# Column-halved up-projection products and GELU for the last chunks of the expert scan

A Trainium2 kernel in raw Bass, reviewed for correctness before it was run.

## The reference

~~~python
import jax, jax.numpy as jnp
from jax import lax
import numpy as np
D_MODEL = 1024
BATCH = 1
SEQ = 512
DEPTH = 2
CHUNK = 64
D_MIX = D_MODEL
D_CONV = D_MIX // 2
D_POOL = D_MIX - D_CONV
CONV_HEADS = 8
CONV_WIDTH = 31
POOL_WINDOWS = (2, 4, 8, 16)
N_POOL_GROUPS = len(POOL_WINDOWS)
POOL_GROUP = D_POOL // N_POOL_GROUPS
D_IN = 2 * D_CONV + D_POOL
PEER_HEADS = 8
N_KEYS = 128
N_EXPERTS = N_KEYS * N_KEYS
D_KEY = 256
D_HALF = D_KEY // 2
PEER_TOPK = 16
PEER_BLOCK = 128
EPS = 1e-6
kernel_name = "hybrid_conv_pool_peer_encoder"
def rmsnorm(x, g):
    xf = x.astype(jnp.float32)
    y = xf * lax.rsqrt(jnp.mean(xf * xf, axis=-1, keepdims=True) + EPS)
    return (y * g.astype(jnp.float32)).astype(x.dtype)
def modulate(h, shift, scale):
    return h * (1 + scale[:, None, :]) + shift[:, None, :]
def conv_mixer(z_val, z_gate, w_dw, b_dw, ln_g, ln_b):
    u = z_val * jax.nn.sigmoid(z_gate)
    y = lax.conv_general_dilated(
        u, w_dw[:, None, :], window_strides=(1,),
        padding=[(CONV_WIDTH - 1, 0)],
        dimension_numbers=("NWC", "WIO", "NWC"),
        feature_group_count=D_CONV) + b_dw
    yf = y.astype(jnp.float32)
    mu = jnp.mean(yf, axis=-1, keepdims=True)
    var = jnp.mean(jnp.square(yf - mu), axis=-1, keepdims=True)
    yn = (yf - mu) * lax.rsqrt(var + EPS) * ln_g.astype(jnp.float32) + ln_b.astype(jnp.float32)
    return jax.nn.silu(yn).astype(z_val.dtype)
def pool_mixer(z, w_grp, b_grp, scale):
    B, S, _ = z.shape
    zf = z.astype(jnp.float32)
    cs = jnp.cumsum(zf, axis=1)
    t1 = jnp.arange(1, S + 1, dtype=jnp.float32)[None, :, None]
    outs = []
    for g, w in enumerate(POOL_WINDOWS):
        sl = slice(g * POOL_GROUP, (g + 1) * POOL_GROUP)
        csg = cs[:, :, sl]
        lagged = jnp.pad(csg, ((0, 0), (w, 0), (0, 0)))[:, :S]
        cnt = jnp.minimum(t1, float(w))
        outs.append((csg - lagged) / cnt - zf[:, :, sl])
    p = jnp.concatenate(outs, axis=-1).astype(z.dtype).reshape(B, S, N_POOL_GROUPS, POOL_GROUP)
    y = jnp.einsum("bsgc,gcd->bsgd", p, w_grp) + b_grp
    return y.reshape(B, S, D_POOL) * scale
def peer(h, w_q, sub_keys, u_tab, v_tab):
    B, S, D = h.shape
    T = B * S
    hf = h.reshape(T, D)
    q = (hf @ w_q).reshape(T, PEER_HEADS, 2, D_HALF)
    s = jnp.einsum("thpd,hpkd->thpk", q, sub_keys).astype(jnp.float32)
    top_v, top_i = lax.top_k(s, PEER_TOPK)
    comb = (top_v[:, :, 0, :, None] + top_v[:, :, 1, None, :]).reshape(
        T, PEER_HEADS, PEER_TOPK * PEER_TOPK)
    best_v, best_j = lax.top_k(comb, PEER_TOPK)
    i1 = jnp.take_along_axis(top_i[:, :, 0], best_j // PEER_TOPK, axis=-1)
    i2 = jnp.take_along_axis(top_i[:, :, 1], best_j % PEER_TOPK, axis=-1)
    idx = (i1 * N_KEYS + i2).astype(jnp.int32)
    gate = jax.nn.softmax(best_v, axis=-1).astype(h.dtype)
    M = PEER_HEADS * PEER_TOPK
    nb = T // PEER_BLOCK
    xs = hf.reshape(nb, PEER_BLOCK, D)
    ids = idx.reshape(nb, PEER_BLOCK, M)
    gs = gate.reshape(nb, PEER_BLOCK, M)
    def block(args):
        xb, ib, gb = args
        a = jnp.einsum("tmd,td->tm", u_tab[ib], xb)
        wgt = gb * jax.nn.gelu(a, approximate=False)
        return jnp.einsum("tm,tmd->td", wgt, v_tab[ib])
    y = lax.map(block, (xs, ids, gs))
    return y.reshape(B, S, D)
def setup_inputs(seed: int = 0) -> dict:
    key = jax.random.key(seed)
    ks = jax.random.split(key, 24)
    f32 = jnp.float32
    D = D_MODEL
    def nrm(k, shape, scale):
        return jax.random.normal(k, shape, f32) * scale
    return {
        "x": nrm(ks[0], (BATCH, SEQ, D), 1.0),
        "c": nrm(ks[1], (BATCH, D), 1.0),
        "w_ada": nrm(ks[2], (DEPTH, D, 6 * D), 0.5 * D ** -0.5),
        "b_ada": nrm(ks[3], (DEPTH, 6 * D), 0.02),
        "norm1_g": 1.0 + nrm(ks[4], (DEPTH, D), 0.05),
        "norm2_g": 1.0 + nrm(ks[5], (DEPTH, D), 0.05),
        "w_in": nrm(ks[6], (DEPTH, D, D_IN), D ** -0.5),
        "w_out": nrm(ks[7], (DEPTH, D_MIX, D), D_MIX ** -0.5),
        "conv_w": nrm(ks[8], (DEPTH, CONV_WIDTH, D_CONV), CONV_WIDTH ** -0.5),
        "conv_b": nrm(ks[9], (DEPTH, D_CONV), 0.02),
        "conv_ln_g": 1.0 + nrm(ks[10], (DEPTH, D_CONV), 0.05),
        "conv_ln_b": nrm(ks[11], (DEPTH, D_CONV), 0.02),
        "pool_w": nrm(ks[12], (DEPTH, N_POOL_GROUPS, POOL_GROUP, POOL_GROUP), POOL_GROUP ** -0.5),
        "pool_b": nrm(ks[13], (DEPTH, N_POOL_GROUPS, POOL_GROUP), 0.02),
        "pool_scale": 1.0 + nrm(ks[14], (DEPTH, D_POOL), 0.1),
        "peer_wq": nrm(ks[15], (DEPTH, D, PEER_HEADS * D_KEY), D ** -0.5),
        "peer_keys": nrm(ks[16], (DEPTH, PEER_HEADS, 2, N_KEYS, D_HALF), D_HALF ** -0.5),
        "peer_u": nrm(ks[17], (DEPTH, N_EXPERTS, D), D ** -0.5),
        "peer_v": nrm(ks[18], (DEPTH, N_EXPERTS, D), (PEER_HEADS * PEER_TOPK) ** -0.5),
        "final_g": 1.0 + nrm(ks[19], (D,), 0.05),
    }
def reference(x, c, w_ada, b_ada, norm1_g, norm2_g, w_in, w_out, conv_w, conv_b,
              conv_ln_g, conv_ln_b, pool_w, pool_b, pool_scale, peer_wq, peer_keys,
              peer_u, peer_v, final_g):
    cond = jax.nn.silu(c)
    for l in range(DEPTH):
        mod = cond @ w_ada[l] + b_ada[l]
        sh1, sc1, g1, sh2, sc2, g2 = jnp.split(mod, 6, axis=-1)
        h = modulate(rmsnorm(x, norm1_g[l]), sh1, sc1)
        z = h @ w_in[l]
        ya = conv_mixer(z[..., :D_CONV], z[..., D_CONV:2 * D_CONV],
                        conv_w[l], conv_b[l], conv_ln_g[l], conv_ln_b[l])
        yb = pool_mixer(z[..., 2 * D_CONV:], pool_w[l], pool_b[l], pool_scale[l])
        mix = jnp.concatenate([ya, yb], axis=-1) @ w_out[l]
        x = x + g1[:, None, :] * mix
        h = modulate(rmsnorm(x, norm2_g[l]), sh2, sc2)
        x = x + g2[:, None, :] * peer(h, peer_wq[l], peer_keys[l], peer_u[l], peer_v[l])
    return rmsnorm(x, final_g)
_drawn_inputs = setup_inputs
def setup_inputs(seed=0):
    import zlib
    import numpy as np
    out = dict(_drawn_inputs(seed))
    spreads = {}
    factors = {'norm1_g': 3.355,
     'norm2_g': 8.0,
     'conv_b': 8.0,
     'conv_ln_g': 5.498,
     'conv_ln_b': 8.0,
     'pool_b': 8.0,
     'peer_wq': 2.858,
     'peer_keys': 2.828,
     'peer_u': 3.158,
     'peer_v': 2.842}
    for name, (base, spread) in spreads.items():
        noise = np.random.default_rng([zlib.crc32(name.encode()), seed]).standard_normal(out[name].shape)
        drawn = base * np.exp(spread * noise) if base else spread * noise
        out[name] = __import__('jax').numpy.asarray(drawn.astype(out[name].dtype))
    for name, factor in factors.items():
        out[name] = (out[name] * factor).astype(out[name].dtype)
    return out
~~~

## The kernel before

This version passed the check below.

Parts that the change does not touch are left out, as marked.

~~~python
from contextlib import ExitStack
import concourse.bass as bass
from concourse import mybir
ALU = mybir.AluOpType
ACT = mybir.ActivationFunctionType
AX_X = mybir.AxisListType.X
F32 = mybir.dt.float32
F32R = mybir.dt.float32r
F16 = mybir.dt.float16
U32 = mybir.dt.uint32
I32 = mybir.dt.int32
P = 128
LOWEST = -3.4028234e38
GATE_UP = 16384.0
COL_NORM1, COL_NORM2, COL_BADA = 0, 8, 16
COL_CONVB, COL_LNG, COL_LNB, COL_POOLB, COL_POOLS, COL_CONVW = 64, 68, 72, 76, 80, 84
def hybrid_encoder(nc, x_in, c_in, ada_t, win_t, wout_t, wq_t, u_t, v_t, keys_in, poolw_in, small_in,
                   finalg_in, ident_in, out):
    DEPTH, N_ADA = ada_t.shape[0], ada_t.shape[1]
    D = ada_t.shape[3]
    KC = D // P
    LAST = DEPTH - 1
    T = x_in.shape[2]
    N_WIN, N_WOUT, N_WQ, N_U, N_V = (w.shape[1] for w in (win_t, wout_t, wq_t, u_t, v_t))
    CONV = N_WIN // 3
    TAPS = 31
    WINDOWS = (2, 4, 8, 16)
    HEADS, TOPK = N_WQ // 2, 16
    SEGS = 2 * HEADS
    TT = T // P
    EPS = 1e-6
    RING = 4
    SHARED = 4
    PE_TAPS = TAPS + SHARED
    OWN_LOW = N_WIN + 2
    SUM_LAG = 3
    ADDED = 5
    TAPS_PER_LOW = 6
    GATED_AT = {18: 1, 34: 2, 50: 3}
    BEGUN = 2
    EARLY_LATER = 4
    LATER_SLOTS = 4
    UPAD, ZPAD = TAPS - 1, max(WINDOWS)
# ... lines 44 to 48 left out
    CHUNKS = base
    ROUNDS = CHUNKS // RING
    NEXT_SLOTS = 8
    NEXT_FROM = 3
    NEXT_ROUNDS = (N_ADA - NEXT_SLOTS) // RING
    ADA_FIRST = 2 * KC
    LATER = N_ADA - ADA_FIRST
    ADA_EARLY = 2
    RETRIEVING = 14 * N_U // 32
    EXTRA = 16
    TG = T - P
    TD = TG - EXTRA
    PICKS = HEADS * TOPK
    GROUPS = P // EXTRA
    EXTRA_TURNS = PICKS // GROUPS
    TURNS = EXTRA_TURNS + PICKS
    ROWS = 4
    EARLY_ROWS = 12
    FETCHED = TURNS - EARLY_ROWS
    TOK = 8
    GTOK = 64
    GBLOCKS = TG // GTOK
    EARLY, LATE = RETRIEVING + 2 * RING, TG // TOK
    G_OF = [(GBLOCKS + 1) // 2, GBLOCKS // 2]
    EARLY_FROM = 12
    FULL_FROM = EARLY_FROM + EARLY_ROWS
    CELLS_AHEAD = 5
    assert ROWS == RING and EARLY_ROWS <= N_U - EARLY - LATE
    assert RING * (FULL_FROM - 1) + 5 * (N_V // RING - FULL_FROM) == FETCHED
    GCH = GTOK // TOK
    PER_BANK = 512 // P
    ga_dram = nc.dram_tensor("ga_scratch", [N_U, P, T], F32, kind="Internal").ap()
    g_dram = nc.dram_tensor("g_scratch", [GBLOCKS, P, N_U, GTOK], F32, kind="Internal").ap()
    ctx = ExitStack()
    with ctx:
        def sb(name, shape, dt=F32):
            return ctx.enter_context(nc.sbuf_tensor(name, shape, dt))
        def sem(name):
            return ctx.enter_context(nc.semaphore(name))
# ... lines 88 to 138 left out
        v_rows = v_t.rearrange("l e p d -> (l e p) d")
        ga_cells = ga_dram.rearrange("e p t -> (e p t)").unsqueeze(1)
        u_flat, z_flat = (t[:, :, :].rearrange("p c t -> p (c t)") for t in (u_pad, z_pad))
        own_rows = [u_flat[:, 0:D], u_flat[:, D:2 * D], z_flat[:, 0:D], part(24, 2)]
# ... lines 143 to 171 left out
        hot1 = hb[:, 2 * TOK * P:6 * TOK * P].rearrange("p (b j q i) -> p b j q i", b=2, j=TOK, q=2)
        bank = ctx.enter_context(nc.psum_tensor("bank", [P, 8, 512], F32))
        tile_landed = [sem(f"tile_landed{s}") for s in range(RING)]
        tile_used = [sem(f"tile_used{s}") for s in range(RING)]
        x_landed, const_landed, cond_landed = sem("x_landed"), sem("const_landed"), sem("cond_landed")
        small_landed, poolw_landed, keys_landed = sem("small_landed"), sem("poolw_landed"), sem("keys_landed")
        consts_made, cond_ready = sem("consts_made"), sem("cond_ready")
        x_new = sem("x_new")
        squared, summed, var_ready, root_ready = sem("squared"), sem("summed"), sem("var_ready"), sem("root_ready")
        roots_made, spread, down_done = sem("roots_made"), sem("spread"), sem("down_done")
        scaled, h_ready = sem("scaled"), sem("h_ready")
        dve_step, act_step, pool_step = sem("dve_step"), sem("act_step"), sem("pool_step")
        coef_ready = sem("coef_ready")
        ada_landed = [sem(f"ada_landed{s}") for s in range(RING)]
        ada_used = [sem(f"ada_used{s}") for s in range(RING)]
        next_landed = [sem(f"next_landed{s}") for s in range(NEXT_SLOTS)]
        next_used = [sem(f"next_used{s}") for s in range(NEXT_SLOTS)]
        later_landed = [sem(f"later_landed{s}") for s in range(LATER_SLOTS)]
        later_used = [sem(f"later_used{s}") for s in range(LATER_SLOTS)]
        sig_ready, u_ready, z_ready = sem("sig_ready"), sem("u_ready"), sem("z_ready")
        pads_zeroed, pooled_ready, pool_product = sem("pads_zeroed"), sem("pooled_ready"), sem("pool_product")
        conv_ready, centered, ln_squared, normed = sem("conv_ready"), sem("centered"), sem("ln_squared"), sem("normed")
        ln_summed = sem("ln_summed")
        taps_made, conv_last, conv_part, last_ready = sem("taps_made"), sem("conv_last"), sem("conv_part"), sem("last_ready")
        mix_a_ready = sem("mix_a_ready")
        hi_ready_h, lo_ready_h = sem("hi_ready_h"), sem("lo_ready_h")
        q_ready, score_product, score_ready = sem("q_ready"), sem("score_product"), sem("score_ready")
        split_hi, chunk_done, gelu_done = sem("split_hi"), sem("chunk_done"), sem("gelu_done")
        ga_stored = [sem(f"ga_stored{s}") for s in range(RING)]
        retrieved, exp_done, gate_ready = sem("retrieved"), sem("exp_done"), sem("gate_ready")
        turned = sem("turned")
        hot_ready, gate_product, gate_copied = sem("hot_ready"), sem("gate_product"), sem("gate_copied")
        g_stored = [sem(f"g_stored{b}") for b in range(2)]
        ga_landed = [sem(f"ga_landed{s}") for s in range(RING)]
        g_landed = [sem(f"g_landed{s}") for s in range(2)]
        w_step, v_high, w_ready = sem("w_step"), sem("v_high"), sem("w_ready")
        own_ready, own_spread, early_landed = sem("own_ready"), sem("own_spread"), sem("early_landed")
        early_cells = [sem(f"early_cells{n}") for n in range(EARLY_ROWS // ROWS)]
        early_weighed, early_used = sem("early_weighed"), sem("early_used")
        cells_landed = [sem(f"cells_landed{n}") for n in range(ROWS)]
        rows_landed = [sem(f"rows_landed{n}") for n in range(ROWS)]
        rows_used, own_done = sem("rows_used"), sem("own_done")
        own_weighed = sem("own_weighed")
        square_added = sem("square_added")
        taps_begun, pool_bias_ready = sem("taps_begun"), sem("pool_bias_ready")
        out_ready, out_stored = sem("out_ready"), sem("out_stored")
        ROOTS = 3
        def wait_landed(eng, l, first, n):
            eng.wait_ge(tile_landed[n % RING], 16 * ROUNDS * l + 16 * first + 16 * (n // RING) + 16)
        def wait_hi(eng, l, first, n):
            eng.wait_ge(split_hi, CHUNKS * l + RING * first + (n + 1))
        def wait_lo(eng, l, first, n):
            eng.wait_ge(tile_used[n % RING], ROUNDS * l + first + (n // RING) + 2)
        def wait_product(eng, l, first, n):
            eng.wait_ge(chunk_done, CHUNKS * l + RING * first + (n + 3))
        def settle(eng):
            eng.nop(nofuse=True)
        block = ctx.enter_context(nc.Block())
        @block.sync
        def _(sp):
            sp.dma_start(x[:, :, :], x_in).then_inc(x_landed, 16)
# ... lines 233 to 235 left out
            with sp.Fori(0, ADA_FIRST // RING) as r:
                for s in range(RING):
                    sp.wait_ge(ada_used[s], r + 1)
                    sp.dma_start(ada[:, s, :], ada_t[0, RING * r + s]).then_inc(ada_landed[s], 16)
            def load_tile(l, src, i, first, n):
                sp.wait_ge(tile_used[n % RING], ROUNDS * l + first + (n // RING + 1))
                sp.dma_start(ring[:, n % RING, :], src[l, i]).then_inc(tile_landed[n % RING], 16)
            def load_later(n):
                sp.wait_ge(later_used[n % LATER_SLOTS], n // LATER_SLOTS + 1)
                sp.dma_start(later(n), ada_t[0, ADA_FIRST + n]).then_inc(later_landed[n % LATER_SLOTS], 16)
            with sp.Fori(0, DEPTH) as l:
# ... lines 247 to 299 left out
                up_rounds(NEXT_FROM + NEXT_ROUNDS, N_U // RING)
                def load_back(first, n):
                    c, slot = RING * first + n, n % RING
                    sp.wait_ge(w_ready, N_V * l + RING * first + (n + 1))
                    if n % 2:
                        pair = n // 2 % 2
                        sp.dma_start(g_in[:, pair, :, :], g_dram[:, :, bass.ds(RING * first + (n - 1), 2), :]
                                     .rearrange("b p c t -> p b (c t)")).then_inc(g_landed[pair], 16)
                    sp.dma_start(ga_in[:, slot, :], ga_dram[c][:, 0:TG]).then_inc(ga_landed[slot], 16)
                load_tile(l, v_t, 0, 0, stages["v"])
                for b in range(2):
                    sp.wait_ge(g_stored[b], 16 * G_OF[b] * l + 16 * G_OF[b] + 16)
                for s in range(RING):
                    sp.wait_ge(ga_stored[s], 16 * (N_U // RING) * l + 16 * (N_U // RING - 2) + 16)
                for n in range(RING):
                    load_back(0, n)
                for s in range(1, RING):
                    load_tile(l, v_t, s, 0, stages["v"] + s)
                for s in range(RING):
                    sp.wait_ge(ga_stored[s], 16 * (N_U // RING) * l + 16 * (N_U // RING) + 16)
                settle(sp)
                with sp.Fori(0, N_V // RING - 1) as r:
# ... lines 322 to 329 left out
        def _(pe):
            for s in range(RING):
                pe.nop().then_inc(tile_used[s], 1)
            pe.nop().then_inc(chunk_done, 2)
            pe.nop().then_inc(gate_product, 2)
            pe.wait_ge(const_landed, 32)
# ... lines 336 to 338 left out
            def sum_square(n_norm, k):
                pe.wait_ge(squared, KC * n_norm + (k + 1))
                mm = sums(sq, k, k, KC - 1)
                if k == KC - 1:
                    mm.then_inc(summed, 1)
            def spread_roots(n_root):
                pe.wait_ge(roots_made, n_root + 1)
                for a in range(TT):
                    root_a = norm_tmp[:, 1, 2 * TT + a:2 * TT + a + 1]
                    mm = pe.matmul(bank[:, 1, a * P:(a + 1) * P], root_a.to_broadcast([P, P]), ident[:, :],
                                   start=True, stop=True)
                mm.then_inc(spread, 1)
            def first_two(l, stage, order, h_base):
                for n in range(2):
# ... lines 353 to 362 left out
                for n in range(2):
                    for i, k in enumerate(order):
                        if n == 0:
                            pe.wait_ge(lo_ready_h, 3 * KC * l + h_base + (i + 1))
                        mm = pe.matmul(bank[:, 2 + n, :], w_hi[:, n, k * P:(k + 1) * P], h_lo[:, k, :],
                                       start=False, stop=(i == KC - 1))
                    mm.then_inc(chunk_done, 1)
            IN_ORDER = list(range(KC))
            def pool_half(l, n):
# ... lines 372 to 379 left out
            def other_half(l):
# ... lines 381 to 391 left out
                for n in range(2):
                    for k in range(CONV):
                        if n == 0:
                            pe.wait_ge(lo_ready_h, 3 * KC * l + KC + CONV + (k + 1))
                        mm = pe.matmul(bank[:, 2 + n, :], w_hi[:, n, k * P:(k + 1) * P], h_lo[:, k, :],
                                       start=False, stop=(k == CONV - 1))
                    mm.then_inc(chunk_done, 1)
            def product(l, first, n, to):
                b = n % 2
                wait_hi(pe, l, first, n)
                for k in range(KC):
                    for part_h in (h_hi, h_lo):
                        pe.matmul(to, w_hi[:, b, k * P:(k + 1) * P], part_h[:, k, :],
                                  start=(k == 0 and part_h is h_hi), stop=False)
                wait_lo(pe, l, first, n)
                for k in range(KC):
                    mm = pe.matmul(to, w_lo[:, b, k * P:(k + 1) * P], h_hi[:, k, :], start=False, stop=(k == KC - 1))
                mm.then_inc(chunk_done, 1)
            for k in range(KC):
                sum_square(0, k)
            with pe.Fori(0, DEPTH) as l:
# ... lines 413 to 421 left out
                for k in range(TAPS):
                    mm = pe.matmul(bank[:, 1, :], tap(k), u_pad[:, CONV - 1, k:k + T], start=(k == 0), stop=(k == TAPS - 1))
                mm.then_inc(conv_last, 1)
                for g in range(CONV):
                    pe.wait_ge(pooled_ready, CONV * l + (g + 1))
                    pe.matmul(bank[:, 4 + g, :], poolw[:, g, :], pooled[:, g, :], start=True, stop=True)\
                      .then_inc(pool_product, 1)
                for i in range(SHARED):
                    k = TAPS - SHARED + i
                    mm = pe.matmul(bank[:, 2, :], tap(TAPS + i), u_pad[:, CONV - 2, k:k + T],
                                   start=(i == 0), stop=(i == SHARED - 1))
                mm.then_inc(conv_part, 1)
                for n, j in enumerate([0, 1, CONV - 1, CONV - 2]):
                    if j == CONV - 1:
# ... lines 436 to 438 left out
                    mm = sums(conv_y, n, j, CONV - 1)
                mm.then_inc(ln_summed, 1)
                pool_half(l, 0)
                pe.wait_ge(centered, CONV * l + CONV)
                for j in range(CONV):
                    pe.wait_ge(ln_squared, CONV * l + (j + 1))
                    mm = sums(sq, j, j, CONV - 1)
                mm.then_inc(ln_summed, 1)
                pool_half(l, 1)
                spread_roots(ROOTS * l + 1)
# ... lines 449 to 454 left out
                for n, k in enumerate([0] + list(range(ADDED + 1, KC))):
                    pe.wait_ge(squared, KC * (2 * l + 1) + (k + 1))
                    mm = sums(sq, n, k, KC - ADDED - 1)
                mm.then_inc(summed, 1)
                spread_roots(ROOTS * l + 2)
                first_two(l, stages["wq"], IN_ORDER, 2 * KC)
# ... lines 461 to 466 left out
                for a in range(TT):
                    if a >= 2:
                        pe.wait_ge(score_ready, 4 * TT * l + 4 * (a - 1))
                    for s in range(SEGS):
                        mm = pe.matmul(bank[:, 4 * (a % 2) + s // 4, (s % 4) * P:(s % 4 + 1) * P],
                                       q_t[:, s, a * P:(a + 1) * P], keys_v[:, s, :], start=True, stop=True)
                        if s % 4 == 3:
                            mm.then_inc(score_product, 1)
                def up_chunk(r, s):
                    pe.wait_ge(gelu_done, N_U * l + RING * r + s + 1)
                    product(l, r, stages["u"] + s, bank[:, s % 2, :])
                pe.wait_ge(score_ready, 4 * TT * l + 4 * TT)
                settle(pe)
                with pe.Fori(0, RETRIEVING // RING + 1) as r:
                    for s in range(RING):
                        up_chunk(r, s)
                pe.wait_ge(gate_ready, l + 1)
                for n, src in enumerate((i1_f, i2_f, gate)):
                    for a in range(TT):
                        mm = pe.transpose(bank[:, 2 + n, a * P:(a + 1) * P], src[:, a, :], ident[:, :])
                mm.then_inc(turned, 1)
                for s in range(RING):
                    up_chunk(RETRIEVING // RING + 1, s)
                with pe.Fori(0, LATE // RING) as r:
                    for s in range(RING):
                        up_chunk(r + EARLY // RING, s)
                        b = s % 2
                        pe.wait_ge(hot_ready, LATE * l + RING * r + s + 1)
                        pe.wait_ge(gate_copied, LATE * l + RING * r + s + 1)
                        for j in range(TOK):
                            to = bank[:, 2 + 2 * b + j // PER_BANK, (j % PER_BANK) * P:(j % PER_BANK + 1) * P]
                            for q in range(2):
                                mm = pe.matmul(to, hot2[:, b, j, :], hot1[:, b, j, q, :], start=(q == 0), stop=(q == 1))
                        mm.then_inc(gate_product, 1)
                with pe.Fori((EARLY + LATE) // RING, N_U // RING) as r:
                    for s in range(RING):
                        up_chunk(r, s)
                def down_chunk(r, s, first=False):
                    b = s % 2
                    wait_hi(pe, l, r, stages["v"] + s)
                    pe.wait_ge(w_ready, N_V * l + RING * r + (s + 1 + RING))
                    for k in list(range(2, KC)) + [0, 1]:
                        if first and k == 0:
                            pe.wait_ge(gelu_done, N_U * l + N_U + 2)
                        for part_w in (v_hi, v_lo):
                            pe.matmul(bank[:, k, 0:TD], w_hi[:, b, k * P:(k + 1) * P], part_w[:, b, 0:TD],
                                      start=(first and part_w is v_hi), stop=False)
                    wait_lo(pe, l, r, stages["v"] + s)
                    for k in range(KC):
                        mm = pe.matmul(bank[:, k, 0:TD], w_lo[:, b, k * P:(k + 1) * P], v_hi[:, b, 0:TD],
                                       start=False, stop=False)
                    mm.then_inc(chunk_done, 1)
                pe.wait_ge(gate_copied, LATE * l + LATE + 2)
                for s in range(RING):
                    down_chunk(0, s, first=(s == 0))
                with pe.Fori(1, N_V // RING - 1) as r:
                    for s in range(RING):
                        down_chunk(r, s)
                for s in range(RING - 1):
                    down_chunk(N_V // RING - 1, s)
                r, s = N_V // RING - 1, RING - 1
                b = s % 2
                wait_hi(pe, l, r, stages["v"] + s)
                wait_lo(pe, l, r, stages["v"] + s)
                pe.wait_ge(w_ready, N_V * l + RING * r + (s + 1 + RING))
                pe.wait_ge(own_done, l + 1)
                for k in range(KC):
                    for w_part, v_part in ((w_hi, v_hi), (w_hi, v_lo), (w_lo, v_hi)):
                        pe.matmul(bank[:, k, 0:TD], w_part[:, b, k * P:(k + 1) * P], v_part[:, b, 0:TD],
                                  start=False, stop=(w_part is w_lo))
                    pe.matmul(bank[:, k, TD:TG], own_x[:, k * P:(k + 1) * P], fold[:, :], start=True, stop=True)
                    pe.matmul(bank[:, k, TG:T], own_y[:, k * P:(k + 1) * P], ident[:, :], start=True, stop=True)\
                      .then_inc(down_done, 1)
                    if k >= SUM_LAG:
                        sum_square(2 * l + 2, k - SUM_LAG)
                pe.nop(nofuse=True).then_inc(chunk_done, 1)
                for k in range(KC - SUM_LAG, KC):
                    sum_square(2 * l + 2, k)
            spread_roots(ROOTS * DEPTH)
        @block.scalar
        def _(act):
            def copy(to, of):
                return act.activation(to, of, ACT.Copy)
            act.nop().then_inc(gelu_done, 2)
            act.nop().then_inc(gate_copied, 2)
            for s in range(RING):
                act.nop().then_inc(ga_stored[s], 16)
            for b in range(2):
                act.nop().then_inc(g_stored[b], 16)
# ... lines 556 to 558 left out
            def root(n_root):
                act.preload_act_table(ACT.Sqrt)
                act.wait_ge(var_ready, n_root + 1)
                act.activation(norm_tmp[:, 1, TT:2 * TT], norm_tmp[:, 1, 0:TT], ACT.Sqrt).then_inc(root_ready, 1)
            def square(n_norm, k):
                act.wait_ge(x_new, KC * n_norm + (k + 1))
                act.activation(sq[:, k, :], x[:, k, :], ACT.Square).then_inc(squared, 1)
            with act.Fori(0, DEPTH) as l:
                def hi(first, n):
                    wait_landed(act, l, first, n)
                    wait_product(act, l, first, n - 2)
                    copy(w_hi[:, n % 2, :], ring[:, n % RING, :]).then_inc(split_hi, 1)
                act.dma_start(small[:, :], small_in[l]).then_inc(small_landed, 16)
                act.dma_start(poolw[:, :, :], poolw_in[l]).then_inc(poolw_landed, 16)
# ... lines 573 to 587 left out
                BEGIN_AT = {6: 1, N_WIN - 1: 2}
# ... lines 589 to 628 left out
                def split_mix(j):
                    act.wait_ge(mix_a_ready, CONV * l + (j + 1))
                    copy(h_hi[:, j, :], mix[:, j, :]).then_inc(hi_ready_h, 1)
                for j in range(CONV):
                    act.wait_ge(normed, CONV * l + (j + 1))
# ... lines 634 to 638 left out
                for n in range(N_WOUT):
                    if n >= 1:
                        square(2 * l + 1, n - 1)
                    if n < N_WOUT - 1:
                        hi(0, stages["wout"] + n + 2)
                square(2 * l + 1, KC - 1)
                hi(0, stages["wout"] + N_WOUT + 1)
                root(ROOTS * l + 2)
                act.wait_ge(coef_ready, 2 * l + 2)
                shift_hi(2 * l + 1, 3 * KC)
                for n in range(N_WQ):
                    hi(0, stages["wq"] + n + 2)
                    copy(q_t[:, n, :], bank[:, 2 + n % 6, :]).then_inc(q_ready, 1)
                for s in range(LATER_SLOTS):
                    act.wait_ge(later_used[s], LATER // LATER_SLOTS + 1)
                for a in range(TT):
                    for b in range(4):
                        act.wait_ge(score_product, 4 * TT * l + (4 * a + b + 1))
                        copy(scores[:, a, 4 * b:4 * b + 4, :],
                             bank[:, 4 * (a % 2) + b, :].rearrange("p (s k) -> p s k", k=P)).then_inc(score_ready, 1)
                def gelu(r, s):
                    act.wait_ge(ga_stored[s], 16 * (N_U // RING) * l + 16 * r + 16)
                    act.activation(norm_tmp[:, s, :], bank[:, s % 2, :], ACT.Gelu).then_inc(gelu_done, 1)
                    act.wait_ge(gelu_done, N_U * l + RING * r + (s + 3))
                    act.dma_start(ga_dram[RING * r + s], norm_tmp[:, s, :]).then_inc(ga_stored[s], 16)
                act.preload_act_table(ACT.Gelu)
                with act.Fori(0, RETRIEVING // RING) as r:
                    for s in range(RING):
                        hi(r, stages["u"] + s + 2)
                        gelu(r, s)
                act.wait_ge(retrieved, TT * l + TT)
                act.activation(gate[:, :, :], gate[:, :, :], ACT.Exp).then_inc(exp_done, 1)
                act.preload_act_table(ACT.Gelu)
                for r in range(RETRIEVING // RING, EARLY // RING):
                    for s in range(RING):
                        hi(r, stages["u"] + s + 2)
                        gelu(r, s)
                act.wait_ge(own_ready, l + 1)
                for g in range(GROUPS):
                    for own, of in zip((own_i, own_e, own_g), (extra_i, extra_e, extra_g)):
                        act.dma_start(own[g * EXTRA:(g + 1) * EXTRA, 0:EXTRA_TURNS],
                                      of[P - EXTRA:P, g * EXTRA_TURNS:(g + 1) * EXTRA_TURNS]).then_inc(own_spread, 16)
                def gate_block(pair, b):
                    for n in range(GCH):
                        r = 2 * GCH // RING * pair + (EARLY + GCH * b + n) // RING
                        s = (GCH * b + n) % RING
                        hi(r, stages["u"] + s + 2)
                        gelu(r, s)
                        act.wait_ge(gate_product, LATE * l + 2 * GCH * pair + (GCH * b + n + 3))
                        if n == 0:
                            act.wait_ge(g_stored[b], 16 * G_OF[b] * l + 16 * pair + 16)
                        for half in range(TOK // PER_BANK):
                            t0 = n * TOK + half * PER_BANK
                            ins = act.activation(g_out[:, b, :, t0:t0 + PER_BANK],
                                                 bank[:, 2 + 2 * (s % 2) + half, :].rearrange("p (t i) -> p i t", i=P),
                                                 ACT.Copy, scale=1.0 / GATE_UP)
                        ins.then_inc(gate_copied, 1)
                    act.wait_ge(gate_copied, LATE * l + 2 * GCH * pair + (GCH * b + GCH + 2))
                    act.dma_start(g_dram[2 * pair + b], g_out[:, b, :, :]).then_inc(g_stored[b], 16)
                with act.Fori(0, GBLOCKS // 2) as pair:
                    for b in range(2):
                        gate_block(pair, b)
                with act.Fori((EARLY + LATE) // RING, N_U // RING - 1) as r:
                    for s in range(RING):
                        hi(r, stages["u"] + s + 2)
                        gelu(r, s)
                def split_v(r, n):
                    b = n % 2
                    act.wait_ge(w_step, N_V * l + RING * r + (n + 1))
                    wait_product(act, l, r, stages["v"] + n - 2)
                    copy(v_hi[:, b, 0:TD], ga_in[:, n % RING, 0:TD]).then_inc(v_high, 1)
                for s in range(RING):
                    if s >= 2:
                        act.wait_ge(w_step, N_V * l + (s - 1))
                        copy(v_hi[:, s - 2, 0:TD], ga_in[:, s - 2, 0:TD]).then_inc(v_high, 1)
                    hi(N_U // RING - 1, stages["u"] + s + 2)
                    gelu(N_U // RING - 1, s)
                def high_rounds(start, end):
                    with act.Fori(start, end) as r:
                        for s in range(RING):
                            split_v(r, s + 2)
                            hi(r, stages["v"] + s + 2)
                high_rounds(0, N_V // RING - 1)
                for s in range(RING - 2):
                    split_v(N_V // RING - 1, s + 2)
                    hi(N_V // RING - 1, stages["v"] + s + 2)
            for k in range(KC):
                square(2 * DEPTH, k)
            root(ROOTS * DEPTH)
        @block.gpsimd
        def _(pool):
            pool.memset(ones[:, :], 1.0).then_inc(consts_made, 1)
            pool.iota(iota_i, [[1, P]], base=0, channel_multiplier=0).then_inc(pool_step, 1)
            pool.wait_ge(pool_step, 1)
            pool.tensor_copy(iota_f[:, :], iota_i[:, 0:16]).then_inc(pool_step, 1)
            pool.tensor_copy(iota_b[:, :], iota_i).then_inc(consts_made, 1)
            pool.memset(row_base[:, :], 0.0).then_inc(consts_made, 1)
            pool.wait_ge(consts_made, 3)
            pool.iota(iota_i[:, 0:1], [[1, 1]], base=T - P, channel_multiplier=1).then_inc(pool_step, 1)
            pool.wait_ge(pool_step, 3)
            pool.tensor_copy(own_token[:, :], iota_i[:, 0:1]).then_inc(consts_made, 1)
            for l in range(DEPTH):
                pool.wait_ge(x_new, 2 * KC * l + KC)
                pool.memset(u_pad[:, :, 0:UPAD], 0.0)
                pool.memset(z_pad[:, :, 0:ZPAD], 0.0)
                pool.memset(psum_a[:, :, 0:ZPAD], 0.0).then_inc(pads_zeroed, 1)
                pool.wait_ge(pads_zeroed, l + 1)
                def lo(first, n):
                    wait_hi(pool, l, first, n)
                    pool.tensor_tensor(w_lo[:, n % 2, :], ring[:, n % RING, :], w_hi[:, n % 2, :].bitcast(F32),
                                       ALU.subtract).then_inc(tile_used[n % RING], 1)
                for n in range(OWN_LOW, N_WIN + RING):
                    lo(0, n)
                with pool.Fori(N_WIN // RING + 1, (stages["u"] + EARLY) // RING) as r:
                    for s in range(RING):
                        lo(r, s)
                pool.wait_ge(own_ready, l + 1)
                pool.wait_ge(own_spread, 16 * 3 * GROUPS * l + 16 * 3 * GROUPS)
                def fetch_rows(n, to, landed):
                    pool.indirect_dma_start(to, None, v_rows,
                                            bass.IndirectOffsetOnAxis(ap=own_i[:, n:n + 1].bitcast(U32), axis=0))\
                        .then_inc(landed, 16)
# ... lines 761 to 773 left out
                for j in range(ROWS - 1):
                    fetch_rows(EARLY_ROWS + j, own_rows[j % ROWS], rows_landed[j % ROWS])
                pool.wait_ge(gate_product, LATE * l + LATE + 2)
                for n in range(EARLY_ROWS):
                    if n == 4:
                        for b in range(2):
                            pool.wait_ge(g_stored[b], 16 * G_OF[b] * l + 16 * G_OF[b] + 16)
                    pool.wait_ge(split_hi, CHUNKS * l + (stages["u"] + EARLY + LATE + n + 1))
                    fetch_rows(n, early_rows[n], early_landed)
                j = ROWS - 1
                fetch_rows(EARLY_ROWS + j, own_rows[j % ROWS], rows_landed[j % ROWS])
                for s in range(RING):
                    pool.wait_ge(ga_stored[s], 16 * (N_U // RING) * l + 16 * (N_U // RING) + 16)
                for j in range(ROWS + 2):
                    fetch_cells(j)
# ... lines 789 to 797 left out
        def _(dve):
            steps = [0]
            POOL_STEPS = sum(w.bit_length() - 1 + 2 for w in WINDOWS)
            STEPS = 3 * 4 + 4 + (CONV - 1) * TAPS - SHARED + 1 - (CONV - 2) * BEGUN + POOL_STEPS + TT * (5 * (SEGS + HEADS) + 12) + 15
# ... lines 802 to 820 left out
            FIRST = 3
# ... lines 822 to 869 left out
            with dve.Fori(0, DEPTH) as l:
# ... lines 871 to 873 left out
                def lo_h(n_norm, n, col):
                    for k in range(KC):
                        dve.wait_ge(hi_ready_h, 3 * KC * l + (n + k + 1))
                        dve.scalar_tensor_tensor(h_lo[:, k, :], h[:, k, :], mod[:, col + k:col + k + 1],
                                                 h_hi[:, k, :].bitcast(F32), ALU.add, ALU.subtract).then_inc(lo_ready_h, 1)
                norm_roots(l, 2 * l, ROOTS * l)
                settle(dve)
# ... lines 881 to 885 left out
                for s in range(NEXT_SLOTS):
                    dve.wait_ge(next_used[s], N_ADA // NEXT_SLOTS * l + 1)
                def add_bias(first, n):
                    link(dve.scalar_tensor_tensor(mod[:, first:first + n], mod_sum[:, first:first + n], 1.0,
                                                  small[:, COL_BADA + first:COL_BADA + first + n], ALU.mult, ALU.add))
# ... lines 891 to 1106 left out
                dve.nop().then_inc(own_ready, 1)
                dve.wait_ge(turned, l + 1)
                count(dve.tensor_copy(i1_t, bank[:, 2, 0:TG]))
                count(dve.tensor_copy(i2_t, bank[:, 3, 0:TG]))
# ... lines 1111 to 1115 left out
                with dve.Fori(0, LATE // RING) as r:
                    for s in range(RING):
                        b = s % 2
                        wait_hi(dve, l, r + (stages["u"] + EARLY) // RING, s)
                        dve.tensor_tensor(w_lo[:, b, :], ring[:, s, :], w_hi[:, b, :].bitcast(F32), ALU.subtract)\
                           .then_inc(tile_used[s], 1)
                        dve.wait_ge(gate_product, LATE * l + RING * r + (s + 1))
                        for j in range(TOK):
                            t = RING * TOK * r + (s * TOK + j)
# ... lines 1125 to 1130 left out
                OF_SLOT = FETCHED // ROWS
                WEIGHED = 2 + OF_SLOT
                def weigh(n):
                    for s in range(ROWS):
                        dve.wait_ge(cells_landed[s], 16 * OF_SLOT * l + 16 * n + 16)
                    cols = bass.ds(ROWS * n + EARLY_ROWS, ROWS)
                    dve.tensor_tensor(own_w[:, cols], own_w[:, cols], own_g[:, cols], ALU.mult).then_inc(own_weighed, 1)
                def add(n, s, to):
                    dve.wait_ge(rows_landed[s], 16 * OF_SLOT * l + 16 * n + 16)
                    dve.wait_ge(own_weighed, WEIGHED * l + n + 3)
# ... lines 1141 to 1163 left out
                for to in (own_x, own_y):
                    dve.memset(to, 0.0).then_inc(own_weighed, 1)
                def weights(r, s):
                    dve.wait_ge(ga_landed[s % RING], 16 * (N_V // RING) * l + 16 * r + (16 * (s // RING) + 16))
# ... lines 1168 to 1171 left out
                def low_halves(r, s):
# ... lines 1173 to 1177 left out
                    dve.tensor_tensor(w_lo[:, b, :], ring[:, s, :], w_hi[:, b, :].bitcast(F32), ALU.subtract)\
                       .then_inc(tile_used[s], 1)
                def step(r, s, own, last=False):
                    low_halves(r, s)
                    if not last:
# ... lines 1183 to 1197 left out
                def five_adds(r, s):
                    four_adds(r + 0 * l, s)
                    if s == 1:
                        add_early(r - EARLY_FROM)
                def four_rounds(q, last=False):
                    for c in range(4 * RING):
                        def some_adds(r, s):
# ... lines 1205 to 1218 left out
                FOURS = (N_V // RING - FULL_FROM) // 4
# ... lines 1220 to 1232 left out
def kernel(**inputs):
# ... lines 1234 to 1236 left out
    L = inputs["w_ada"].shape[0]
    D = inputs["w_ada"].shape[1]
    KC = D // P
# ... lines 1240 to 1269 left out
    for name, v in arrays.items():
        arrays[name] = v = np.ascontiguousarray(v)
        args[name] = nc.dram_tensor(name, v.shape, mybir.dt.from_np(v.dtype), kind="ExternalInput").ap()
    seq = a["x"].shape[1]
    out = nc.dram_tensor("out", [P, KC, seq], F32, kind="ExternalOutput").ap()
# ... lines 1275 to 1278 left out
~~~

## The change

In the last 16 up-projection chunks of each layer, each 512-token product is computed as two 256-column halves in separate PSUM banks. ScalarE can then run GELU on the first half while TensorE still works on the second, which shortens the path from the last product to the stored activation. A new semaphore, `half_done`, announces the first half; `chunk_done` still announces the whole chunk. The first down-projection chunk moves its wait for the last GELU ahead of bank 6, since banks 6 and 7 now hold second halves.

~~~diff
--- before.py
+++ after.py
@@ -198,9 +198,9 @@
         q_ready, score_product, score_ready = sem("q_ready"), sem("score_product"), sem("score_ready")
         split_hi, chunk_done, gelu_done = sem("split_hi"), sem("chunk_done"), sem("gelu_done")
         ga_stored = [sem(f"ga_stored{s}") for s in range(RING)]
         retrieved, exp_done, gate_ready = sem("retrieved"), sem("exp_done"), sem("gate_ready")
-        turned = sem("turned")
+        turned, half_done = sem("turned"), sem("half_done")
         hot_ready, gate_product, gate_copied = sem("hot_ready"), sem("gate_product"), sem("gate_copied")
         g_stored = [sem(f"g_stored{b}") for b in range(2)]
         ga_landed = [sem(f"ga_landed{s}") for s in range(RING)]
         g_landed = [sem(f"g_landed{s}") for s in range(2)]
@@ -497,17 +497,36 @@
                             to = bank[:, 2 + 2 * b + j // PER_BANK, (j % PER_BANK) * P:(j % PER_BANK + 1) * P]
                             for q in range(2):
                                 mm = pe.matmul(to, hot2[:, b, j, :], hot1[:, b, j, q, :], start=(q == 0), stop=(q == 1))
                         mm.then_inc(gate_product, 1)
+                def up_halves(r, s):
+                    b = s % 2
+                    pe.wait_ge(gelu_done, N_U * l + RING * r + s + 1)
+                    wait_hi(pe, l, r, stages["u"] + s)
+                    for half in range(2):
+                        cols = slice(half * T // 2, (half + 1) * T // 2)
+                        to = bank[:, 6 * half + b, 0:T // 2]
+                        for k in range(KC):
+                            for part_h in (h_hi, h_lo):
+                                pe.matmul(to, w_hi[:, b, k * P:(k + 1) * P], part_h[:, k, cols],
+                                          start=(k == 0 and part_h is h_hi), stop=False)
+                        if half == 0:
+                            wait_lo(pe, l, r, stages["u"] + s)
+                        for k in range(KC):
+                            mm = pe.matmul(to, w_lo[:, b, k * P:(k + 1) * P], h_hi[:, k, cols],
+                                           start=False, stop=(k == KC - 1))
+                        if half == 0:
+                            mm.then_inc(half_done, 1)
+                    mm.then_inc(chunk_done, 1)
                 with pe.Fori((EARLY + LATE) // RING, N_U // RING) as r:
                     for s in range(RING):
-                        up_chunk(r, s)
+                        up_halves(r, s)
                 def down_chunk(r, s, first=False):
                     b = s % 2
                     wait_hi(pe, l, r, stages["v"] + s)
                     pe.wait_ge(w_ready, N_V * l + RING * r + (s + 1 + RING))
                     for k in list(range(2, KC)) + [0, 1]:
-                        if first and k == 0:
+                        if first and k == 6:
                             pe.wait_ge(gelu_done, N_U * l + N_U + 2)
                         for part_w in (v_hi, v_lo):
                             pe.matmul(bank[:, k, 0:TD], w_hi[:, b, k * P:(k + 1) * P], part_w[:, b, 0:TD],
                                       start=(first and part_w is v_hi), stop=False)
@@ -697,12 +716,20 @@
                     act.dma_start(g_dram[2 * pair + b], g_out[:, b, :, :]).then_inc(g_stored[b], 16)
                 with act.Fori(0, GBLOCKS // 2) as pair:
                     for b in range(2):
                         gate_block(pair, b)
+                TAIL = N_U - EARLY - LATE
+                def gelu_halves(r, s):
+                    act.wait_ge(ga_stored[s], 16 * (N_U // RING) * l + 16 * r + 16)
+                    act.wait_ge(half_done, TAIL * l + RING * r + (s + 1 - EARLY - LATE))
+                    act.activation(norm_tmp[:, s, 0:T // 2], bank[:, s % 2, 0:T // 2], ACT.Gelu)
+                    hi(r, stages["u"] + s + 2)
+                    act.activation(norm_tmp[:, s, T // 2:T], bank[:, 6 + s % 2, 0:T // 2], ACT.Gelu).then_inc(gelu_done, 1)
+                    act.wait_ge(gelu_done, N_U * l + RING * r + (s + 3))
+                    act.dma_start(ga_dram[RING * r + s], norm_tmp[:, s, :]).then_inc(ga_stored[s], 16)
                 with act.Fori((EARLY + LATE) // RING, N_U // RING - 1) as r:
                     for s in range(RING):
-                        hi(r, stages["u"] + s + 2)
-                        gelu(r, s)
+                        gelu_halves(r, s)
                 def split_v(r, n):
                     b = n % 2
                     act.wait_ge(w_step, N_V * l + RING * r + (n + 1))
                     wait_product(act, l, r, stages["v"] + n - 2)
@@ -710,10 +737,9 @@
                 for s in range(RING):
                     if s >= 2:
                         act.wait_ge(w_step, N_V * l + (s - 1))
                         copy(v_hi[:, s - 2, 0:TD], ga_in[:, s - 2, 0:TD]).then_inc(v_high, 1)
-                    hi(N_U // RING - 1, stages["u"] + s + 2)
-                    gelu(N_U // RING - 1, s)
+                    gelu_halves(N_U // RING - 1, s)
                 def high_rounds(start, end):
                     with act.Fori(start, end) as r:
                         for s in range(RING):
                             split_v(r, s + 2)
~~~

## The check

The check is the build for the chip, then a run in the instruction-level simulator with its race detector on. The run must end, and the outputs must be finite and agree with the reference within bounds. The ways it can end:

A. it passes
B. a data race: two accesses to the same memory (SBUF, PSUM or DRAM) that nothing orders, a PSUM bank conflict among them
C. a semaphore race: a wait that different increments can meet, or an increment or clear that is not ordered with a wait and can change what the wait sees
D. deadlock or hang: instructions wait on each other for ever, whether the build finds the cycle, the simulator stops, or the run times out
E. NaN or inf turns up in an output or on the way
F. wrong values: finite, but they differ from the reference by more than the check allows
G. a read of memory that was never written or still holds another tile's data, or an access out of bounds
H. the build refuses the kernel: no space, an operand or instruction that the hardware rules do not allow, or a check of the builder such as low-precision accumulation
I. the chip stops the program with an error

## The review, before the run

**Numbers.** T = 512, N_U = 128, RING = 4, RETRIEVING = 56, EARLY = 64, LATE = 48. The tail is chunks 112 to 127, so `TAIL` = 16 and r runs from 28 to 31.

**Semaphore counts.**
- `half_done` has one source, the last matmul of half 0, with 16 increments per layer. The wait `TAIL * l + RING * r + (s + 1 - EARLY - LATE)` starts at 16l + 112 - 111 = 16l + 1 and ends at 16l + 16.
- `chunk_done` and `gelu_done` still rise once per chunk, on the last matmul of half 1 and on the second activation.

**PSUM banks.**
- Chunk c uses banks b and 6+b with b = c % 2. While ScalarE reads bank b, TensorE writes 6+b or the two banks of the other parity.
- Chunk c+2 reuses both banks. `pe.wait_ge(gelu_done, N_U * l + RING * r + s + 1)`, with the initial 2, means that chunk c's GELU is done. The first activation carries no increment, but it precedes the second on the same in-order engine. `gate_block` already signals two activations with one increment.
- Banks 6 and 7 were last read by the score copies, and TensorE waited for all of `score_ready`. Gate products use banks 2 to 5 and the transposes use 2 to 4.
- The second activation reads 6+b after `hi(r, stages["u"] + s + 2)`, whose `wait_product` asks for this same chunk's `chunk_done`.
- The down projection goes through banks 2, 3, 4, 5, 6, 7, 0, 1. The wait for every GELU now stands before bank 6, so it also covers 7, 0 and 1. Banks 2 to 5 are covered by the `gate_copied` wait.

**Written bits.** Each half opens with `start` in its own bank and closes with `stop`; no two open groups share a bank. Only columns 0:256 are written and only those are read. The down projection's first matmul per bank has `start`, so stale bits do no harm.

**Weight buffers.** Both halves read `w_hi[b]` and `w_lo[b]`. `hi` for c+2 overwrites `w_hi[b]` only after `chunk_done` of c, which now follows half 1. The low half for c+2 follows that `hi`. `wait_lo` before the first use of `w_lo` covers half 1 by program order.

**norm_tmp and the store.** `ga_stored[s]` is awaited before the first half is written, so the previous round's DMA has finished. The DMA out waits for `gelu_done` of this chunk, which implies both halves.

**Deadlock.** The doubtful place is the reordering on ScalarE: `hi` for c+2 now follows a wait on half 0 of chunk c. In the old code that `hi` already waited for the whole product c, so nothing feeding product c can depend on it. `half_done` is a weaker condition. In the last round, the `w_step` waits at s = 2 and 3 keep their place: `hi` for chunk 127 is still issued at s = 1, and v chunk 0 at s = 2. Moving the down wait from bank 0 to bank 6 passes no increment.

**Order used as a proxy.** `gelu_done` of c still implies `hi` of c+2, because that copy lies between the activations. `split_hi` of c+2 still implies GELU of c-1, so the paced `fetch_rows` waits protect no less than before.

**Entry to the tail.** `gate_block` ends with `hi` of chunk 113 and GELU of 111. The tail starts at product 112, with GELU 110 awaited.

**Shapes and numerics.** `cols` is 0:256 then 256:512, matching the two destinations in `norm_tmp`. The accumulation order per element is unchanged. The visible declarations come to roughly 133 semaphores, under the 256 on the core, of which some are reserved.

**Least trusted place.** The claim that nothing hidden touches banks 6 and 7 during the up phase. The visible transposes, gate products and score waits all support it, and the old first down chunk wrote those banks with no wait aimed at such a reader.

Chances: A 90%, B 4%, C 1%, D 2%, E 0.5%, F 1%, G 0.5%, H 1%, I 0%.
Forecast: A

## The result

The version passed the check. It also gave the right result on a Trainium2 chip.

## An earlier try

An earlier version of this change failed with a data race:

~~~text
PsumBankConflict: PSUM bank conflict (core 0): Activation READ(bank) and the earlier PE WRITE(bank) both use PSUM bank 0, partitions 0-31, and nothing orders them: the earlier instruction is PE instruction #4514 and engine Activation is only synchronized with PE instructions through #4490. Two engines may not access one 2048-byte PSUM bank within the same 32-partition quadrant at the same time, reads included and whether or not their bytes overlap (here partitions 0-127 on PE and 0-127 on Activation): the bank is one single-ported RAM per partition and the hardware does not arbitrate. On trn2 the NEFF runs to completion and NRT reports TRAINIUM_NC_ERROR_TYPE_PSUM_COLLISION (NRT_EXEC_COMPLETED_WITH_ERR, code 1004), a colliding read can return corrupted data and a colliding Activation or DVE write is mostly dropped; measured for every pairing of a PE write, an Activation read or write and a DVE read or write in one block, clean across quadrants and across banks. Order the two with a semaphore wait, or put them on different banks. (neuron-cc's scheduler fences such pairs, in a pass concourse does not run; Tile serializes the accesses to each PSUM bank.)
[cut]
~~~

From that version to this one:

~~~diff
--- before.py
+++ after.py
@@ -498,19 +498,19 @@
                             for q in range(2):
                                 mm = pe.matmul(to, hot2[:, b, j, :], hot1[:, b, j, q, :], start=(q == 0), stop=(q == 1))
                         mm.then_inc(gate_product, 1)
                 def up_halves(r, s):
                     b = s % 2
                     pe.wait_ge(gelu_done, N_U * l + RING * r + s + 1)
                     wait_hi(pe, l, r, stages["u"] + s)
                     for half in range(2):
                         cols = slice(half * T // 2, (half + 1) * T // 2)
-                        to = bank[:, b, cols]
+                        to = bank[:, 6 * half + b, 0:T // 2]
                         for k in range(KC):
                             for part_h in (h_hi, h_lo):
                                 pe.matmul(to, w_hi[:, b, k * P:(k + 1) * P], part_h[:, k, cols],
                                           start=(k == 0 and part_h is h_hi), stop=False)
                         if half == 0:
                             wait_lo(pe, l, r, stages["u"] + s)
                         for k in range(KC):
                             mm = pe.matmul(to, w_lo[:, b, k * P:(k + 1) * P], h_hi[:, k, cols],
                                            start=False, stop=(k == KC - 1))
@@ -519,19 +519,19 @@
                     mm.then_inc(chunk_done, 1)
                 with pe.Fori((EARLY + LATE) // RING, N_U // RING) as r:
                     for s in range(RING):
                         up_halves(r, s)
                 def down_chunk(r, s, first=False):
                     b = s % 2
                     wait_hi(pe, l, r, stages["v"] + s)
                     pe.wait_ge(w_ready, N_V * l + RING * r + (s + 1 + RING))
                     for k in list(range(2, KC)) + [0, 1]:
-                        if first and k == 0:
+                        if first and k == 6:
                             pe.wait_ge(gelu_done, N_U * l + N_U + 2)
                         for part_w in (v_hi, v_lo):
                             pe.matmul(bank[:, k, 0:TD], w_hi[:, b, k * P:(k + 1) * P], part_w[:, b, 0:TD],
                                       start=(first and part_w is v_hi), stop=False)
                     wait_lo(pe, l, r, stages["v"] + s)
                     for k in range(KC):
                         mm = pe.matmul(bank[:, k, 0:TD], w_lo[:, b, k * P:(k + 1) * P], v_hi[:, b, 0:TD],
                                        start=False, stop=False)
                     mm.then_inc(chunk_done, 1)
@@ -717,19 +717,19 @@
                 with act.Fori(0, GBLOCKS // 2) as pair:
                     for b in range(2):
                         gate_block(pair, b)
                 TAIL = N_U - EARLY - LATE
                 def gelu_halves(r, s):
                     act.wait_ge(ga_stored[s], 16 * (N_U // RING) * l + 16 * r + 16)
                     act.wait_ge(half_done, TAIL * l + RING * r + (s + 1 - EARLY - LATE))
                     act.activation(norm_tmp[:, s, 0:T // 2], bank[:, s % 2, 0:T // 2], ACT.Gelu)
                     hi(r, stages["u"] + s + 2)
-                    act.activation(norm_tmp[:, s, T // 2:T], bank[:, s % 2, T // 2:T], ACT.Gelu).then_inc(gelu_done, 1)
+                    act.activation(norm_tmp[:, s, T // 2:T], bank[:, 6 + s % 2, 0:T // 2], ACT.Gelu).then_inc(gelu_done, 1)
                     act.wait_ge(gelu_done, N_U * l + RING * r + (s + 3))
                     act.dma_start(ga_dram[RING * r + s], norm_tmp[:, s, :]).then_inc(ga_stored[s], 16)
                 with act.Fori((EARLY + LATE) // RING, N_U // RING - 1) as r:
                     for s in range(RING):
                         gelu_halves(r, s)
                 def split_v(r, n):
                     b = n % 2
                     act.wait_ge(w_step, N_V * l + RING * r + (n + 1))
                     wait_product(act, l, r, stages["v"] + n - 2)
~~~

## Which parts matter

Each of these was run through the same check:

- the change without its part at lines 501 to 503 (from `with pe.Fori((EARLY + LATE) // RING, N_U // RING) as r:`) of the kernel before: deadlocked ("DeadlockException: Deadlock detected! / simulate(): machine quiescent with 7 timeline(s) still parked — deadlock: /   core 0 I-10954: parked on SemWait { wait: SyncWait { sync_type: semaphore, id: 183, ant_name: Some("split_hi"), wait_mode: sem_ge_reg, wait_value: None, wait_reg: Some("DVE_tmp_10951") }, receive_overhead_ns: 7 }")

## Why

The change rests on one fact: while ScalarE reads one half, TensorE must be writing a different PSUM bank.

**Banks within one chunk.** `to = bank[:, 6 * half + b, 0:T // 2]` puts half 0 in bank b and half 1 in bank 6 + b. ScalarE starts on bank b after `act.wait_ge(half_done, ...)`, and TensorE is then at work in bank 6 + b or, once half 1 is done, in the two banks of the next chunk. The earlier try decides that this is needed. It used `to = bank[:, b, cols]`, so both halves lay in one bank at disjoint columns. The detector refused it: ScalarE read bank 0, was synchronized with TensorE through #4490, and #4514 was an unordered write. The gap of 24 equals the 3 × KC = 24 matmuls of one half. That fits a write from half 1, if numbers step once per matmul. The bytes did not overlap, but the rule counts the bank and the quadrant.

**Second half.** The second activation has no wait of its own. Its order comes from `hi(r, stages["u"] + s + 2)` just before it, whose `wait_product` asks for `chunk_done` of the same chunk. The increment sits on the last matmul of half 1. Moving `hi` behind the second activation would leave that read unordered (not run).

**Reuse by a later chunk.** Chunk c + 2 takes the same two banks. `pe.wait_ge(gelu_done, N_U * l + RING * r + s + 1)` with the initial 2 is met only when the second GELU of c is done. The first GELU precedes it on the same engine.

**Entry to the down projection.** Banks are written in the order 2 to 7, then 0 and 1. The wait for all GELUs moved to `if first and k == 6:` because banks 6 and 7 now hold second halves. `hi` for the first v chunk is issued at s = 2 of the last up round, before the second GELU of chunk 126, so `wait_hi` does not cover those reads. Left at `k == 0`, no visible wait would order the down writes to bank 7 after the GELU of chunk 127. That slip was not run: the earlier try differs in the banks and in this wait together.

**Counts.** The tail has 16 chunks, 112 to 127. `half_done` rises 16 times per layer, and the waits run from 16l + 1 to 16l + 16. The run with the loop at `with pe.Fori((EARLY + LATE) // RING, N_U // RING) as r:` left as before deadlocked. `up_chunk` never raises `half_done`, so ScalarE stops in its first `gelu_halves`. The `hi` for chunk 114 stands after that wait in code order, so `split_hi` stops rising. The tool shows a wait on `split_hi` whose register bears DVE's name, one of seven parked timelines. Which line it belongs to is not shown.

**Weights.** `w_hi[b]` and `w_lo[b]` are read by both halves. `chunk_done` comes only after half 1, so `hi` for c + 2 cannot overwrite `w_hi[b]` early, and the low half for c + 2 is computed from that new `w_hi[b]`.

**Store.** `norm_tmp[:, s, :]` is refilled only after `ga_stored[s]` of the previous round, and the DMA waits for `gelu_done` of this chunk.

**Not settled.** No run tested the move to `k == 6` alone, or the position of `hi`. No timing is shown, so any gain in speed is open.

## On a chip

The result states that this version also gave the right result on a Trainium2 chip, so a right result on the chip is reported for the run that was made. According to the Trainium skill's PSUM page, a same-bank overlap on the chip needs both engines there at once and may corrupt reads near the window's edge without an error, so a clean chip run alone would be weaker evidence than the race detector's. How fast the halved tail runs on the chip rests on nothing shown.

## The review in hindsight

The forecast was right. The deciding step was "While ScalarE reads bank b, TensorE writes 6+b or the two banks of the other parity", which is the very property the earlier try lacked. The review then closed two places where this bank split could have gone wrong: the second activation, ordered through the `wait_product` inside `hi`, and the down projection, where it listed the bank order and found the `gelu_done` wait ahead of banks 6, 7, 0 and 1.

Its count of `half_done`, 16 increments against waits 16l + 1 to 16l + 16, agrees with the pass. The run with the producer loop left on `up_chunk` shows that the increments are needed, since without them the kernel deadlocks; it does not test the count.

Its least trusted place, hidden users of banks 6 and 7 during the up phase, could not be closed from the visible lines. The pass shows no conflict there.

## What to carry to other kernels

When one PSUM result is split so that another engine can start early, put the parts in different banks, or in different 32-partition quadrants: disjoint columns of one bank still conflict. After moving a part to a new bank, follow that bank to its next writer and check that the wait protecting the old place stands before the new one too. When a consumer waits on a new semaphore, check that every producer path raises it. One loop left on the old routine can stop the consumer and everything issued after its wait on that engine.
